# A change to a kernel

A Trainium2 kernel in raw Bass. Each change is traced through the code before it is run; then its result is given, and at the end why.

## The inputs

From the reference program:

~~~python
D_MODEL = 1024
BATCH = 1
SEQ = 512
DEPTH = 2
HEAD_DIM = 64
Q_BLOCK = 128
ROPE_THETA = 10000.0
NORM_EPS = 1e-6
A_HEADS = 4
A_V_DIM = 2 * HEAD_DIM
B_HEADS = 8
B_PATTERNS = ((128, 1), (512, 4), (2048, 16))
C_HEADS = 4
C_NOPE_DIM = 64
C_ROPE_DIM = 32
C_V_DIM = 128
C_Q_RANK = 384
C_KV_RANK = 256
D_HEADS = 4
D_HEAD_DIM = 128
MIX_WIDTH = A_HEADS * A_V_DIM + B_HEADS * HEAD_DIM
EVEN_WIDTHS = (A_HEADS * 2 * HEAD_DIM, A_HEADS * 2 * HEAD_DIM, A_HEADS * A_V_DIM,
               B_HEADS * HEAD_DIM, B_HEADS * HEAD_DIM, B_HEADS * HEAD_DIM)
ODD_WIDTHS = (C_Q_RANK, C_KV_RANK, C_ROPE_DIM,
              D_HEADS * D_HEAD_DIM, D_HEADS * D_HEAD_DIM, D_HEADS * D_HEAD_DIM)
EVEN_IN = 3072
ODD_IN = 2208
D_FF = 2816
CONV_WIDTH = 3
N_EVEN = (DEPTH + 1) // 2
N_ODD = DEPTH // 2
kernel_name = "hybrid_diff_dilated_mla_stickbreak_trunk"
_drawn_inputs = setup_inputs
def setup_inputs(seed: int = 0) -> dict:
    key = jax.random.key(seed)
    ks = iter(jax.random.split(key, 32))
    def dense(shape, fan_in):
        return jax.random.normal(next(ks), shape, jnp.float32) * (fan_in ** -0.5)
    def gain(shape):
        return 1.0 + 0.02 * jax.random.normal(next(ks), shape, jnp.float32)
    def small(shape, std):
        return std * jax.random.normal(next(ks), shape, jnp.float32)
    return {
        "x": jax.random.normal(next(ks), (BATCH, SEQ, D_MODEL), jnp.float32),
        "mix_norm_g": gain((DEPTH, D_MODEL)),
        "ffn_norm_g": gain((DEPTH, D_MODEL)),
        "final_norm_g": gain((D_MODEL,)),
        "ab_w_in": dense((N_EVEN, D_MODEL, EVEN_IN), D_MODEL),
        "a_lambda_q1": small((N_EVEN, HEAD_DIM), 0.1),
        "a_lambda_k1": small((N_EVEN, HEAD_DIM), 0.1),
        "a_lambda_q2": small((N_EVEN, HEAD_DIM), 0.1),
        "a_lambda_k2": small((N_EVEN, HEAD_DIM), 0.1),
        "a_subln_g": gain((N_EVEN, A_V_DIM)),
        "ab_w_out": dense((N_EVEN, MIX_WIDTH, D_MODEL), MIX_WIDTH),
        "cd_w_in": dense((N_ODD, D_MODEL, ODD_IN), D_MODEL),
        "c_q_norm_g": gain((N_ODD, C_Q_RANK)),
        "c_w_uq": dense((N_ODD, C_Q_RANK, C_HEADS * (C_NOPE_DIM + C_ROPE_DIM)), C_Q_RANK),
        "c_kv_norm_g": gain((N_ODD, C_KV_RANK)),
        "c_w_ukv": dense((N_ODD, C_KV_RANK, C_HEADS * (C_NOPE_DIM + C_V_DIM)), C_KV_RANK),
        "cd_w_out": dense((N_ODD, MIX_WIDTH, D_MODEL), MIX_WIDTH),
        "ffn_w_up": dense((DEPTH, D_MODEL, 2 * D_FF), D_MODEL),
        "ffn_conv_w": dense((DEPTH, CONV_WIDTH, D_FF), CONV_WIDTH),
        "ffn_conv_b": small((DEPTH, D_FF), 0.01),
        "ffn_w_down": dense((DEPTH, D_FF, D_MODEL), D_FF),
    }
def setup_inputs(seed=0):
    import zlib
    import numpy as np
    out = dict(_drawn_inputs(seed))
    spreads = {}
    factors = {'ffn_norm_g': 2.963,
     'final_norm_g': 2.995,
     'a_lambda_q1': 8.0,
     'a_subln_g': 4.072,
     'c_q_norm_g': 8.0,
     'c_kv_norm_g': 8.0,
     'ffn_conv_b': 8.0}
    for name, (base, spread) in spreads.items():
        noise = np.random.default_rng([zlib.crc32(name.encode()), seed]).standard_normal(out[name].shape)
        drawn = base * np.exp(spread * noise) if base else spread * noise
        out[name] = __import__('jax').numpy.asarray(drawn.astype(out[name].dtype))
    for name, factor in factors.items():
        out[name] = (out[name] * factor).astype(out[name].dtype)
    return out
~~~

## The kernel

This version passes the check below. Parts that the changes do not touch are left out, as marked.

~~~python
import math
from contextlib import ExitStack
import concourse.bass as bass
from concourse import mybir
SEQ, DM, DFF = 512, 1024, 2816
NT = SEQ // 128
KT = DM // 128
FT = DFF // 128
UNIT = 2048
LO_COLS = 512
IN_COLS = 4 * 384
EPS = 1e-6
LAM_INIT = 0.8 - 0.6 * math.exp(-0.3 * 0)
# ... lines 14 to 22 left out
W_UKV = W_UQ + 1
W_OUT1 = W_UKV + 1
# ... lines 25 to 31 stand in the diff
    f32, f32r, bf16 = mybir.dt.float32, mybir.dt.float32r, mybir.dt.bfloat16
    ACT, ALU, AX = mybir.ActivationFunctionType, mybir.AluOpType, mybir.AxisListType
    ds = bass.ds
    n_tiles = W_ALL
    with ExitStack() as ctx:
        def sb(name, shape, dt=f32):
            return ctx.enter_context(nc.sbuf_tensor(name, shape, dt))
        def sem(name):
            return ctx.enter_context(nc.semaphore(name))
        x = sb("x", [128, NT, DM])
        hT_hi = sb("hT_hi", [128, KT, SEQ], f32r)
        hT_lo = sb("hT_lo", [128, KT, SEQ], f32r)
        w_raw = sb("w_raw", [128, 2, UNIT])
        w_hi = sb("w_hi", [128, 2, UNIT], f32r)
        w_lo = sb("w_lo", [128, 2, UNIT], f32r)
# ... lines 47 to 61 left out
        xn = sb("xn", [128, 2, DM])
        probs = xn[:, 0, :].rearrange("p (a n) -> p a n", a=2)
        probsT = xn[:, 1, :].rearrange("p (a n) -> p a n", a=2)
        stage_mem = sb("stage", [128, 1024])
# ... lines 66 to 72 left out
        tmp = sb("tmp", [128, 2, SEQ])
        gain = sb("gain", [128, DM])
        cst = sb("cst", [128, C_END])
        vec = sb("vec", [128, V_END])
        mask_bf = sb("mask_bf", [128, M_END], bf16)
        ident_bf = sb("ident_bf", [128, 128], bf16)
        ones = sb("ones", [128, 1])
        sub_gain = sb("sub_gain", [128, 128])
        neg_lam = sb("neg_lam", [128, 1])
        lam_s = sb("lam_s", [128, 4])
        ss = sb("ss", [128, 16])
        var = sb("var", [128, 16])
# ... lines 85 to 90 stand in the diff
        ratio = sb("ratio", [128, 4])
        o_tmp = sb("o_tmp", [128, 128])
        ident = cst[:, C_ID:C_ID + 128]
        cmul = cst[:, C_CMUL:C_CMUL + 512]
# ... lines 95 to 100 left out
        masks_f32 = region[:, 12288:12288 + M_END]
        split_at = region_at + 4 * (12288 + M_END)
# ... lines 103 to 114 stand in the diff
        ss_ready, var_ready, sd_ready = sem("ss_ready"), sem("var_ready"), sem("sd_ready")
        src_ready = sem("src_ready")
        turned, turn_hi, turn_lo = sem("turned"), sem("turn_hi"), sem("turn_lo")
        part_low, part_sum = sem("part_low"), sem("part_sum")
        head_high, head_low = sem("head_high"), sem("head_low")
        rope_ready, qk_turned, qT_ready, kT_ready = sem("rope_ready"), sem("qk_turned"), sem("qT_ready"), sem("kT_ready")
        scores_ready, max_ready, exp_ready, mult_ready = sem("scores_ready"), sem("max_ready"), sem("exp_ready"), sem("mult_ready")
        pT_ready, pT_copied, pv_ready, o_ready = sem("pT_ready"), sem("pT_copied"), sem("pv_ready"), sem("o_ready")
        mix_ready = sem("mix_ready")
        conv_started, conv_done, silu_ready = [[sem(f"{n}{l}") for l in range(2)] for n in
                                               ("conv_started", "conv_done", "silu_ready")]
        val_bank_free = [sem(f"val_bank_free{l}") for l in range(2)]
        act_hi, act_lo = [[sem(f"{n}{l}") for l in range(2)] for n in ("act_hi", "act_lo")]
# ... lines 128 to 137 left out
        class Own:
            def __init__(self, eng, steps):
                self.eng, self.steps, self.n, self.shift = eng, steps, 0, 0
            def mark(self, ins):
                ins.then_inc(self.steps, 1)
                self.n += 1
                return self.n
            def wait(self, value):
                self.eng.wait_ge(self.steps, self.shift + value)
            def link(self, ins):
                self.wait(self.mark(ins))
            def loop(self, i, turns, marks):
                start, self.shift = self.n, i * marks
                def end():
# ... lines 152 to 165 stand in the diff
                  11: (("q", 3, BOTH),), 12: (("kv", 0, (0,)), ("kv", 1, (0,))), 13: (("kv", 0, (1,)), ("kv", 1, (1,))),
                  14: (("kv", 2, BOTH),), 15: (("kv", 3, BOTH),)}
# ... lines 168 to 184 left out
        OUT_ADD = {0: 0, 1: 1, 3: 2, 4: 3, 5: 4, 6: 5, 8: 6}
        @block.sync
# ... lines 187 to 200 stand in the diff
            with sp.Fori(1, n_tiles // 2) as j:
                for slot in range(2):
                    sp.wait_ge(w_lo_ready, 2 * j + slot - 1)
                    sp.dma_start(w_raw[:, slot, :].unsqueeze(1),
                                 weights[ds(2 * j + slot, 1), :, :].rearrange("m p n -> p m n"))\
                      .then_inc(w_loaded[slot], 16)
            if n_tiles % 2:
                sp.wait_ge(w_lo_ready, n_tiles - 2)
# ... lines 209 to 215 stand in the diff
        def _(pool):
            own = Own(pool, pool_own)
            def split_lo(m, slot, used=UNIT, step=LO_COLS):
                pool.wait_ge(w_hi_ready, m + 1)
                for c in range(0, used, step):
                    cols = slice(c, c + step)
                    ins = pool.tensor_tensor(w_lo[:, slot, cols], w_raw[:, slot, cols],
                                             w_hi[:, slot, cols].bitcast(f32), ALU.subtract)
                ins.then_inc(w_lo_ready, 1)
# ... lines 225 to 237 left out
            def rope_tile(g, t):
                pool.wait_ge(part_sum, 4 * g + (t + 1))
                src = y[:, t, ds(384 * g, 256)].rearrange("p (m d) -> p m d", m=4)
                t1, t2 = (tmp[:, j, 256 * (t % 2):256 * (t % 2) + 256].rearrange("p (m d) -> p m d", m=4) for j in range(2))
# ... lines 242 to 266 left out
            t1 = c_tmp[:, 0, 0:128].rearrange("p (t d) -> p t d", t=NT).unsqueeze(2)
# ... lines 268 to 275 left out
            for t in range(NT):
                pool.wait_ge(q_scaled, t + 1)
                q4 = q_tok[:, t, :].rearrange("p (h d) -> p h d", h=4)[:, :, 64:96]
                t1, t2 = (c_tmp[:, j, 128 * t:128 * t + 128].rearrange("p (h d) -> p h d", h=4) for j in range(2))
# ... lines 280 to 287 left out
        def _(sc):
            own = Own(sc, act_own)
            def split_hi(slot, fill, used=UNIT):
                sc.wait_ge(w_loaded[slot], 16 * fill)
                sc.activation(w_hi[:, slot, 0:used], w_raw[:, slot, 0:used], ACT.Copy).then_inc(w_hi_ready, 1)
            def split_piece(m, a, b, last):
                sc.wait_ge(w_loaded[m % 2], 16 * (m // 2 + 1))
                ins = sc.activation(w_hi[:, m % 2, a:b], w_raw[:, m % 2, a:b], ACT.Copy)
                if last:
                    ins.then_inc(w_hi_ready, 1)
            def split_after(n):
                if n + 2 < n_tiles:
                    sc.wait_ge(mm_done, 4 * (n + 1))
                    split_hi(n % 2, n // 2 + 2)
# ... lines 302 to 308 stand in the diff
                gains_asked[0] += 1
            roots = [0]
            def root(a, b):
                sc.wait_ge(var_ready, roots[0] + 1)
                roots[0] += 1
                sc.activation(sd[:, a:b], var[:, a:b], ACT.Sqrt).then_inc(sd_ready, 1)
            def inverse_root(a, b):
                sc.wait_ge(var_ready, roots[0] + 1)
                roots[0] += 1
# ... lines 318 to 327 stand in the diff
                              accum_out=ss[:, t:t + 1]).then_inc(ss_ready, 1)
            turns = [0]
            def turn_tile(t):
                for g in range(2):
                    b = 2 * t + g
                    sc.wait_ge(turned, 8 * turns[0] + b + 1)
                    sc.activation(hT_hi[:, 4 * g:4 * g + 4, t * 128:(t + 1) * 128],
                                  ps[:, b, :].rearrange("p (j n) -> p j n", j=4), ACT.Copy).then_inc(turn_hi, 1)
# ... lines 336 to 368 left out
            def head_highs(g, between=None):
                for m in range(2):
                    if m and between:
                        between()
                    rows = slice(64 * m, 64 * m + 64)
                    sc.wait_ge(qk_turned, 3 * g + 2 * m + 1)
                    sc.activation(q_split[rows, m, :], ps[rows, 2, :], ACT.Copy, scale=0.125).then_inc(head_high, 1)
                    sc.wait_ge(qk_turned, 3 * g + 2 + m)
# ... lines 377 to 383 stand in the diff
                if k >= 2:
# ... lines 385 to 388 left out
                else:
                    sc.activation(probs[:, m, 0:w], ps[:, m, 0:w], ACT.Exp, bias=neg_max[:, k:k + 1],
                                  accum_out=den[:, k:k + 1]).then_inc(exp_ready, 1)
            def exp_map(g, k):
# ... lines 393 to 396 left out
                sc.activation(probs[:, m, 0:w], ps[:, m, 0:w], ACT.Exp, bias=neg_max[:, k:k + 1],
                              accum_out=den[:, k:k + 1]).then_inc(exp_ready, 1)
# ... lines 399 to 474 left out
            def mlp(l, n0):
                n1 = n0 + FT
                def pair(i, before_last_split=None):
                    for s in range(2):
                        sc.wait_ge(mm_done, 8 * i + 4 * n0 + 2 * s + 2)
                        col = V_CONV + l * FT * 4 + 4 * s
                        sc.activation(qk[:, s, :], ps[:, s, :], ACT.Identity,
                                      scale=vec[:, ds(8 * i + (col + 2), 1)],
# ... lines 483 to 512 left out
                with sc.Fori(0, 2) as i:
                    for b in range(2):
                        sc.wait_ge(mm_done, 8 * i + 4 * (n1 + b + 5))
                        split_hi(b, i + ((n1 + 4) // 2 + 2))
                        halves(0, 8 * i + (2 + 4 * b), b)
# ... lines 518 to 549 stand in the diff
                attention_b(g, more)
# ... lines 551 to 559 left out
            def d_query(h):
                sc.wait_ge(mm_done, 4 * ((W_DQK, W_DQK + 1, W_D23, W_D23 + 1)[h]) + 2)
                sc.activation(qk[:, h, :], ps[:, (0, 2, 4, 4)[h], :], ACT.Copy, scale=128 ** -0.5).then_inc(d_q, 1)
# ... lines 563 to 655 left out
        def _(ve):
            own = Own(ve, dve_own)
            roots = [0]
            norms = [0]
            turns = [0]
            def variance(a, b, scale, last=True):
                ins = ve.tensor_scalar(var[:, a:b], ss[:, a:b], scale, EPS, ALU.mult, ALU.add)
                if last:
                    ins.then_inc(var_ready, 1)
# ... lines 665 to 677 stand in the diff
                own.link(ve.tensor_tensor(rs_a[:, cols], sd[:, cols], sd[:, cols], ALU.mult))
                own.link(ve.scalar_tensor_tensor(rs_a[:, cols], rs_a[:, cols], -0.5, var[:, cols], ALU.mult, ALU.mult))
                own.link(ve.scalar_tensor_tensor(rstd[:, cols], rs_a[:, cols], 1.5, sd[:, cols], ALU.add, ALU.mult))
            def split_lo(m, slot, used=UNIT):
                ve.wait_ge(w_hi_ready, m + 1)
                ve.tensor_tensor(w_lo[:, slot, 0:used], w_raw[:, slot, 0:used], w_hi[:, slot, 0:used].bitcast(f32),
                                 ALU.subtract).then_inc(w_lo_ready, 1)
            def lows(b):
                t, g = b // 2, b % 2
                ve.wait_ge(turn_hi, 8 * turns[0] + b + 1)
                hi = hT_hi[:, 4 * g:4 * g + 4, t * 128:(t + 1) * 128]
# ... lines 689 to 695 left out
            def tile_variance(k, t):
                ve.wait_ge(ss_ready, 4 * k + t + 1)
                variance(t, t + 1, 1.0 / DM)
            def scale_x(k, t, dst):
                if dst is xn and t >= 2:
                    ve.wait_ge(turned, 8 * turns[0] + 2 * (t - 1))
                ve.scalar_tensor_tensor(xn[:, t % 2, :] if dst is xn else dst[:, t, :], x[:, t, :],
                                        rstd[:, t:t + 1], gain[:, :], ALU.mult, ALU.mult).then_inc(src_ready, 1)
            def tile_lows(t):
                lows(2 * t)
                lows(2 * t + 1)
            def norm(k, n):
# ... lines 708 to 711 left out
                for t in range(2):
                    add_to_x(n, t)
                    if after_output and t == 1:
                        late_first(n, 3)
# ... lines 716 to 722 stand in the diff
                tile_lows(1)
                tile_variance(k, 2)
# ... lines 725 to 733 left out
            def head_lows(g):
                for m in range(2):
                    rows, other = slice(64 * m, 64 * m + 64), slice(64 - 64 * m, 128 - 64 * m)
                    ve.wait_ge(head_high, 4 * g + 2 * m + 1)
                    ve.scalar_tensor_tensor(q_split[other, m, :], ps[rows, 2, :], 0.125, q_split[rows, m, :].bitcast(f32),
                                            ALU.mult, ALU.subtract).then_inc(head_low, 1)
                    ve.wait_ge(head_high, 4 * g + 2 * m + 2)
                    ve.tensor_tensor(k_low[:, m, :], ps[:, m, :], k_high[:, m, :].bitcast(f32), ALU.subtract)\
# ... lines 742 to 753 stand in the diff
                ve.tensor_tensor(hT_lo[:, place:place + 4, t * 128:(t + 1) * 128],
                                 ps[:, bank, :].rearrange("p (j n) -> p j n", j=4), hi.bitcast(f32),
                                 ALU.subtract).then_inc(half_lo, 1)
            def add_early(n0, f, bank=None):
# ... lines 758 to 760 left out
                ve.tensor_tensor(xs, xs, ps[:, bank or 4 + f % 2, :], ALU.add).then_inc(early_added, 1)
# ... lines 762 to 775 left out
            def heads_out(kind, h, g, i):
                bank = ps[:, 6 + i % 2, :]
# ... lines 778 to 880 left out
            def mlp(l, n0):
# ... lines 882 to 921 left out
                for t in range(NT):
                    part = x[:, t, 0:512]
                    ins = ve.tensor_tensor(part, part, ps[:, t, :], ALU.add)
                    if l == 1:
                        ins.then_inc(front_added, 1)
# ... lines 927 to 973 stand in the diff
                cos, sin = (tab[:, t, :].unsqueeze(1).broadcast_to([128, 4, 64]) for tab in (cos64, sin64))
                own.mark(ve.tensor_tensor(t1, src, cos, ALU.mult))
                own.mark(ve.tensor_tensor(t2[:, :, 0:32], src[:, :, 32:64], sin[:, :, 0:32], ALU.mult))
                own.link(ve.tensor_tensor(t2[:, :, 32:64], src[:, :, 0:32], sin[:, :, 32:64], ALU.mult))
                ve.tensor_tensor(stage_q(t), t1[:, 0:2, :], t2[:, 0:2, :], ALU.add).then_inc(rope_ready, 1)
                k1, k2 = (tt[:, 2:4, :].unsqueeze(2).broadcast_to([128, 2, 2, 64]) for tt in (t1, t2))
# ... lines 980 to 990 stand in the diff
                end = own.loop(g, 4, 12)
# ... lines 992 to 994 left out
            def sub_norm(t, h):
                o = y[:, t, 384 * h:384 * h + 128]
                ins = ve.scalar_tensor_tensor(o, o, rstd[:, 4 * t + h:4 * t + h + 1], sub_gain[:, :], ALU.mult, ALU.mult)
                if h == 3:
                    ins.then_inc(src_ready, 1)
# ... lines 1000 to 1072 left out
            for t in range(NT):
# ... lines 1074 to 1077 left out
                ve.tensor_scalar(v_tok[:, t, :].rearrange("p (c h d) -> p c h d", c=2, h=2),
                                 kv[:, :, :, 64:192], rstd[:, 4 + t:5 + t], None, ALU.mult).then_inc(kv_scaled, 1)
            for t in range(NT):
                half_low(8 + t + 1, O_BANK[t], 4, t)
            for g in (8, 9):
                attention_c(g - 8, g)
# ... lines 1084 to 1090 stand in the diff
            ve.wait_ge(front_squared, 4)
            own.link(ve.tensor_scalar(var[:, 4:8], ss[:, 4:8], 1.0 / DM, EPS, ALU.mult, ALU.add))
            def scale_back(t):
                ve.scalar_tensor_tensor(final[:, t, 512:1024], x[:, t, 512:1024], rstd[:, t:t + 1], gain[:, 512:1024],
                                        ALU.mult, ALU.mult).then_inc(src_ready, 1)
            for t in range(NT):
# ... lines 1097 to 1100 left out
                ve.wait_ge(ss_ready, 4 * 4 + t + 1)
# ... lines 1102 to 1113 left out
        def _(pe):
            PASSES = ((hT_hi, w_hi), (hT_hi, w_lo), (hT_lo, w_hi))
# ... lines 1116 to 1126 stand in the diff
                for t in range(NT):
                    turn_tile(t, source, ready)
                turns[0] += 1
            norms = [0]
            def turn_xn(t):
# ... lines 1132 to 1138 stand in the diff
                    if step[0] == "x":
                        if not final_norm():
                            turn_xn(t)
# ... lines 1142 to 1146 left out
                    if step == "A0":
                        pe.wait_ge(w_lo_ready, n + 1)
                    if step == "B0":
                        pe.wait_ge(w_hi_ready, n + 2)
# ... lines 1151 to 1153 left out
                    for k, m in products:
# ... lines 1155 to 1157 left out
                        bank = t + (4 if step[0] == "B" else a_bank)
# ... lines 1159 to 1211 left out
            def tok_ready(t):
                pe.wait_ge(turn_lo, 8 * (turns[0] - 1) + 2 * t + 2)
# ... lines 1214 to 1219 left out
            def turn_half(source, t, bank):
                for j in range(4):
                    ins = pe.transpose(ps[:, bank, 128 * j:128 * j + 128], source(t, j), ident)
# ... lines 1223 to 1229 stand in the diff
                        pe.wait_ge(half_lo, t - 1)
                    turn_half(half_source(0, True), t, 4 + t % 2)
# ... lines 1232 to 1234 left out
            def early_product(l, n0, place, f, bank=None):
                c, t = f // 4, f % 4
                if t == 0:
                    pe.wait_ge(w_lo_ready, n0 + c + 1)
# ... lines 1239 to 1267 left out
            def part_product(g, u, bank, passes, first, last):
                half, t = u // 4, u % 4
                for k in range(4):
                    for n in passes:
                        h_, w_ = PASSES[n]
                        ins = pe.matmul(ps[:, bank, 0:384], h_[:, 4 * half + k, t * 128:(t + 1) * 128],
                                        w_[:, half, k * 384:(k + 1) * 384], start=first and k == 0 and n == passes[0],
                                        stop=last and k == 3 and n == passes[-1])
                if last:
                    ins.then_inc(mm_done, 1)
# ... lines 1278 to 1433 left out
            def mlp(l, n0):
# ... lines 1435 to 1476 left out
                for j in (6, 7, 8):
# ... lines 1478 to 1525 stand in the diff
            for g, more in ((4, "first"), (5, "next"), (6, "last"), (7, "")):
# ... lines 1527 to 1530 left out
            pe.wait_ge(w_lo_ready, W_DQK + 2)
            for s in range(2):
                channels((W_DQK + 1) % 2, s, ps[:, 2 + s:3 + s, :])
            for half in range(2):
                pe.wait_ge(w_lo_ready, W_DV + half + 1)
# ... lines 1536 to 1665 left out
            for g in (8, 9):
# ... lines 1667 to 1677 stand in the diff
    masks[:, M_STRICT:M_STRICT + 128] = np.where(k < q, 0.0, -1e30)
    for s in range(4):
        d = q - k + 128 * (3 - s)
        seen = ((d >= 0) & (d <= 128)).astype(np.float32) + ((d >= 0) & (d % 4 == 0)) + ((d >= 0) & (d % 16 == 0))
        consts[:, C_CMUL + 128 * s:C_CMUL + 128 * s + 128] = seen
        masks[:, M_DIL + 128 * s:M_DIL + 128 * s + 128] = np.where(seen > 0, 0.0, -1e30)
    for dim, c0, s0 in ((64, C_COS64, C_SIN64), (32, C_COS32, C_SIN32)):
        inv = (np.float32(10000.0) ** (-np.arange(0, dim, 2, dtype=np.float32) / np.float32(dim))).astype(np.float32)
        ang = np.arange(SEQ, dtype=np.float32)[:, None] * inv[None, :]
        cos, sin = np.cos(ang).astype(np.float32), np.sin(ang).astype(np.float32)
        for base, tab in ((c0, np.concatenate([cos, cos], 1)), (s0, np.concatenate([-sin, sin], 1))):
            consts[:, base:base + NT * dim] = tab.reshape(NT, 128, dim).transpose(1, 0, 2).reshape(128, -1)
    return consts, masks
def _weight_tiles(ab_w_in, ab_w_out, cd_w_in, c_w_uq, c_w_ukv, cd_w_out, ffn_w_up, ffn_w_down):
# ... lines 1692 to 1711 left out
    def mlp(l):
        gate, val = channels(ffn_w_up[l][:, :DFF]), channels(ffn_w_up[l][:, DFF:])
        up = [t for pair in zip(gate, val) for t in pair]
        units = [ffn_w_down[l].reshape(FT, 128, DM)[k, :, 512 * c:512 * c + 512] for c in range(2) for k in range(FT)]
# ... lines 1716 to 1730 left out
def kernel(x, mix_norm_g, ffn_norm_g, final_norm_g, ab_w_in, a_lambda_q1, a_lambda_k1, a_lambda_q2, a_lambda_k2,
           a_subln_g, ab_w_out, cd_w_in, c_q_norm_g, c_w_uq, c_kv_norm_g, c_w_ukv, cd_w_out, ffn_w_up, ffn_conv_w,
           ffn_conv_b, ffn_w_down):
# ... lines 1734 to 1753 stand in the diff
    args = [nc.dram_tensor(name, v.shape, mybir.dt.from_np(v.dtype), kind="ExternalInput").ap()
            for name, v in arrays.items()]
    out = nc.dram_tensor("out", (1, SEQ, DM), mybir.dt.float32, kind="ExternalOutput").ap()
# ... lines 1757 to 1759 left out
~~~

## The check

Each version is built for the chip and then run in the instruction-level simulator with its race detector on. The run must end, and the outputs must be finite and agree with the reference within bounds. A version can fail by a data race, a semaphore race, a deadlock, NaN or inf, wrong values, a read of memory that it has not written, or a refusal by the build. The simulator fills memory that was never written with NaN and refuses most reads of bytes that still belong to an earlier tile.

## Change 1, to the kernel above

~~~diff
--- before.py
+++ after.py
@@ -25,7 +25,7 @@
 W_UP1 = W_OUT1 + 4
 W_DN1 = W_UP1 + FT
 W_ALL = W_DN1 + FT // 2
-C_ID, C_CMUL, C_COS64, C_SIN64, C_COS32, C_SIN32, C_END = 0, 128, 640, 896, 1152, 1280, 1408
+C_ID, C_GAIN, C_CMUL, C_COS64, C_SIN64, C_COS32, C_SIN32, C_END = 0, 128, 136, 648, 904, 1160, 1288, 1416
 M_CAUSAL, M_STRICT, M_DIL, M_END = 0, 128, 256, 768
 V_LAM, V_SUB, V_CONV, V_CG, V_END = 0, 256, 384, 384 + 2 * FT * 4, 384 + 2 * FT * 4 + 5
 def trunk_program(nc, x_in, weights, consts, masks, vectors, gains, out):
@@ -85,6 +85,7 @@
         sd = sb("sd", [128, 16])
         rstd = sb("rstd", [128, 16])
         rs_a = sb("rs_a", [128, 16])
+        rstd_in = sb("rstd_in", [128, 4])
         neg_max = sb("neg_max", [128, 8])
         den = sb("den", [128, 8])
         rden = sb("rden", [128, 8])
@@ -103,12 +104,13 @@
         q_split, k_high, k_low = (nc.alloc_sbuf_tensor_at(n, [128, 2, SEQ], f32r, offset=split_at + 4 * 2 * SEQ * j)
                                   for j, n in enumerate(("q_split", "k_high", "k_low")))
         ps = ctx.enter_context(nc.psum_tensor("ps", [128, 8, 512], f32))
-        x_loaded = [sem(f"x_loaded{t}") for t in range(NT)]
         ident_loaded, cst_loaded, vec_loaded, mask_loaded = sem("ident_loaded"), sem("cst_loaded"), sem("vec_loaded"), sem("mask_loaded")
         gain_loaded, out_stored = sem("gain_loaded"), sem("out_stored")
         w_loaded = [sem("w_loaded0"), sem("w_loaded1")]
         w_hi_ready, w_lo_ready, mm_done = sem("w_hi_ready"), sem("w_lo_ready"), sem("mm_done")
-        first_high = sem("first_high")
+        first_loaded, warm_ready = sem("first_loaded"), sem("warm_ready")
+        front_loaded, back_loaded = [sem(f"front_loaded{t}") for t in range(3)], sem("back_loaded")
+        first_high, first_low, scale_ready = sem("first_high"), sem("first_low"), sem("scale_ready")
         masks_ready, ones_ready = sem("masks_ready"), sem("ones_ready")
         lam_dots, lam_exps = sem("lam_dots"), sem("lam_exps")
         x_done = sem("x_done")
@@ -152,14 +154,16 @@
                     assert self.n - start == marks, self.n - start
                     self.n, self.shift = start + turns * marks, 0
                 return end
-        def load_x(eng, t):
-            eng.dma_start(x[:, t, :], x_in[0, t * 128:(t + 1) * 128, :]).then_inc(x_loaded[t], 16)
+        def load_x(eng, t0, t1, c, loaded):
+            src = x_in[0, t0 * 128:t1 * 128, c:c + 512].rearrange("(t p) n -> p t n", p=128)
+            eng.dma_start(x[:, t0:t1, c:c + 512], src).then_inc(loaded, 16)
         def norm_base(k):
             return 4 * (k - 1)
         def unit(k):
             return k // 2, k % 2, 128 * (k // 2 + 1)
         X_STEPS, A_FREE, B_FREE = (4, 5, 7, 8), 6, 8
-        FIRST_BANK = (6, 2, 4, 6)
+        FIRST_BANK = (6, 7, 2, 3)
+        FIRST_TURN = (0, 1, 4, 5)
         BOTH = (0, 1)
         D_PROJECT = {0: (0, 5), 1: (5, 10), 2: (10, 15), 3: (15, 20), 4: (20, 24), 5: (24, 28), 6: (28, 32)}
         D_FILL = {7: (("q", 0, (0,)),), 8: (("q", 1, (0,)),), 9: (("q", 0, (1,)), ("q", 1, (1,))), 10: (("q", 2, BOTH),),
@@ -187,14 +191,13 @@
         def _(sp):
             def load(m, slot, used=UNIT):
                 sp.dma_start(w_raw[:, slot, 0:used], weights[m, :, 0:used]).then_inc(w_loaded[slot], 16)
-            load_x(sp, 0)
-            sp.dma_start(gain[:, :], gains[:, 0, :]).then_inc(gain_loaded, 16)
             sp.dma_start(cst[:, 0:C_CMUL], consts[:, 0:C_CMUL]).then_inc(ident_loaded, 16)
-            load(0, 0, IN_COLS)
-            load_x(sp, 1)
+            sp.dma_start(w_raw[:, 0, 0:768], weights[0, :, 0:768]).then_inc(first_loaded, 16)
+            sp.dma_start(w_raw[:, 0, 768:IN_COLS], weights[0, :, 768:IN_COLS]).then_inc(w_loaded[0], 16)
+            load_x(sp, 1, 2, 0, front_loaded[1])
+            load_x(sp, 2, 4, 0, front_loaded[2])
             load(1, 1, IN_COLS)
-            for t in range(2, NT):
-                load_x(sp, t)
+            load_x(sp, 0, 4, 512, back_loaded)
             sp.dma_start(cst[:, C_CMUL:], consts[:, C_CMUL:]).then_inc(cst_loaded, 16)
             sp.dma_start(vec[:, :], vectors).then_inc(vec_loaded, 16)
             sp.dma_start(masks_f32, masks).then_inc(mask_loaded, 16)
@@ -209,7 +212,7 @@
                 load(n_tiles - 1, (n_tiles - 1) % 2)
             for t in range(NT):
                 sp.wait_ge(front_scaled, t + 1)
-                sp.wait_ge(src_ready, 5 * NT + t + 1)
+                sp.wait_ge(src_ready, 4 * NT + t + 1)
                 sp.dma_start(out[0, t * 128:(t + 1) * 128, :], final[:, t, :]).then_inc(out_stored, 16)
             sp.wait_ge(out_stored, 16 * NT)
         @block.gpsimd
@@ -302,7 +305,7 @@
             def split_after_in_loop(i, n0):
                 sc.wait_ge(mm_done, 8 * i + 4 * (n0 + 1))
                 split_hi(n0 % 2, i + (n0 // 2 + 2))
-            gains_asked = [1]
+            gains_asked = [0]
             def load_gain():
                 g = gains_asked[0]
                 sc.dma_start(gain[:, :], gains[:, g, :]).then_inc(gain_loaded, 16)
@@ -318,10 +321,7 @@
                 own.link(sc.activation(sd[:, a:b], var[:, a:b], ACT.Ln))
                 sc.activation(sd[:, a:b], sd[:, a:b], ACT.Exp, scale=-0.5).then_inc(sd_ready, 1)
             def square(k, t):
-                if k == 0:
-                    sc.wait_ge(x_loaded[t], 16)
-                else:
-                    sc.wait_ge(x_done, norm_base(k) + t + 1)
+                sc.wait_ge(x_done, norm_base(k) + t + 1)
                 if t >= 1:
                     sc.wait_ge(ss_ready, 4 * k + t)
                 sc.activation(tmp[:, :, :].rearrange("p a n -> p (a n)"), x[:, t, :], ACT.Square,
@@ -377,7 +377,8 @@
                     sc.activation(k_high[:, m, :], ps[:, m, :], ACT.Copy).then_inc(head_high, 1)
             def copy_low(g, u, bank):
                 sc.wait_ge(mm_done, 8 * g + (u + 1))
-                sc.activation(y[:, u, ds(384 * g, 384)], ps[:, bank, 0:384], ACT.Copy).then_inc(part_low, 1)
+                sc.activation(y[:, u, ds(384 * g, 384)], ps[:, bank, 0:384], ACT.Copy, scale=rstd_in[:, u:u + 1])\
+                  .then_inc(part_low, 1)
             def exp_unit(kind, g, k):
                 i, m, w = unit(k)
                 sc.wait_ge(max_ready, 8 * g + k + 1)
@@ -518,32 +519,49 @@
                 sc.wait_ge(mm_done, 4 * (n1 + 9))
                 split_hi(0, (n1 + 8) // 2 + 2)
                 halves(0, 18, 0)
+            load_x(sc, 0, 1, 0, front_loaded[0])
             sc.preload_act_table_set("sqrt_and_others")
-            square(0, 0)
-            root(0, 1)
+            def gained_high(half, t):
+                sc.wait_ge(turned, 4 * half + t + 1)
+                for j in range(4):
+                    k = 4 * half + j
+                    ins = sc.activation(hT_hi[:, k, t * 128:(t + 1) * 128], ps[:, FIRST_TURN[t], 128 * j:128 * j + 128],
+                                        ACT.Copy, scale=cst[:, C_GAIN + k:C_GAIN + k + 1])
+                ins.then_inc(turn_hi, 1)
+            def square_in(t):
+                sc.activation(tmp[:, :, :].rearrange("p a n -> p (a n)"), x[:, t, :], ACT.Square,
+                              accum_out=ss[:, t:t + 1]).then_inc(ss_ready, 1)
+            sc.wait_ge(ident_loaded, 16)
+            gained_high(0, 0)
             sc.wait_ge(w_loaded[0], 16)
-            sc.activation(w_hi[:, 0, 0:768], w_raw[:, 0, 0:768], ACT.Copy).then_inc(w_hi_ready, 1)
-            turn_tile(0)
-            square(0, 1)
+            sc.activation(w_hi[:, 0, 768:IN_COLS], w_raw[:, 0, 768:IN_COLS], ACT.Copy).then_inc(w_hi_ready, 1)
+            gained_high(0, 1)
+            gained_high(0, 2)
             split_hi(1, 1, IN_COLS)
-            root(1, 2)
-            square(0, 2)
-            turn_tile(1)
-            root(2, 3)
-            square(0, 3)
-            root(3, 4)
-            turn_tile(2)
-            turn_tile(3)
+            gained_high(0, 3)
+            sc.wait_ge(front_loaded[0], 16)
+            sc.wait_ge(back_loaded, 16)
+            square_in(0)
+            gained_high(1, 0)
+            sc.wait_ge(front_loaded[1], 16)
+            sc.wait_ge(ss_ready, 1)
+            square_in(1)
+            gained_high(1, 1)
+            gained_high(1, 2)
+            root(0, 4)
+            gained_high(1, 3)
             turns[0] += 1
             sc.preload_act_table_set("natural_log_exp_and_others")
             load_gain()
-            for n in range(2):
-                sc.wait_ge(mm_done, (5, 8)[n])
-                split_hi(n, 2, IN_COLS)
-            head_highs(0)
-            copy_low(1, 0, 3)
+            sc.wait_ge(mm_done, 1)
+            split_hi(0, 2, IN_COLS)
             sc.wait_ge(lam_dots, 1)
             sc.activation(lam_s[:, 2:4], lam_s[:, 0:2], ACT.Exp).then_inc(lam_exps, 1)
+            sc.wait_ge(mm_done, 8)
+            split_hi(1, 2, IN_COLS)
+            sc.wait_ge(scale_ready, 1)
+            copy_low(1, 0, 4)
+            head_highs(0)
             with sc.Fori(0, 4) as g:
                 attention_a(g)
             for g, more in ((4, "first"), (5, "next"), (6, "last"), (7, "")):
@@ -665,13 +683,13 @@
                     roots[0] += 1
                 else:
                     own.link(ins)
-            def rsqrt(a, b):
+            def rsqrt(a, b, out=rstd):
                 ve.wait_ge(sd_ready, roots[0])
                 cols = slice(a, b)
                 own.link(ve.reciprocal(rstd[:, cols], sd[:, cols]))
                 own.link(ve.tensor_tensor(rs_a[:, cols], rstd[:, cols], rstd[:, cols], ALU.mult))
                 own.link(ve.scalar_tensor_tensor(rs_a[:, cols], rs_a[:, cols], -0.5, var[:, cols], ALU.mult, ALU.mult))
-                own.link(ve.scalar_tensor_tensor(rstd[:, cols], rs_a[:, cols], 1.5, rstd[:, cols], ALU.add, ALU.mult))
+                own.link(ve.scalar_tensor_tensor(out[:, cols], rs_a[:, cols], 1.5, rstd[:, cols], ALU.add, ALU.mult))
             def refine(a, b):
                 ve.wait_ge(sd_ready, roots[0])
                 cols = slice(a, b)
@@ -716,7 +734,7 @@
                     tile_variance(k, t)
                     rsqrt(t, t + 1)
                     if t == 0:
-                        ve.wait_ge(gain_loaded, 16 * (k + 1))
+                        ve.wait_ge(gain_loaded, 16 * k)
                     scale_x(k, t, xn)
                 add_to_x(n, 2)
                 tile_lows(0)
@@ -742,12 +760,14 @@
                       .then_inc(head_low, 1)
             def copy_whole(t):
                 ve.wait_ge(mm_done, (2, 4, 6, 8)[t])
-                ve.tensor_copy(y[:, t, 0:384], ps[:, FIRST_BANK[t], 0:384]).then_inc(part_sum, 1)
+                ve.tensor_scalar(y[:, t, 0:384], ps[:, FIRST_BANK[t], 0:384], rstd_in[:, t:t + 1], None, ALU.mult)\
+                  .then_inc(part_sum, 1)
             def add_part(g, u):
                 ve.wait_ge(mm_done, 8 * g + (u + 1))
                 ve.wait_ge(part_low, 4 * (g - 1) + (u - 3))
                 dst = y[:, u - 4, ds(384 * g, 384)]
-                ve.tensor_tensor(dst, dst, ps[:, 4 + u % 2, 0:384], ALU.add).then_inc(part_sum, 1)
+                ve.scalar_tensor_tensor(dst, ps[:, 4 + u % 2, 0:384], rstd_in[:, u - 4:u - 3], dst, ALU.mult, ALU.add)\
+                  .then_inc(part_sum, 1)
             def half_low(count, bank, place, t):
                 ve.wait_ge(half_hi, count)
                 hi = hT_hi[:, place:place + 4, t * 128:(t + 1) * 128]
@@ -927,47 +947,61 @@
                 lows_of(32, 0, 6, 1)
                 for j in range(8, 11):
                     lows_of(4 * j + 4, 0, 4 * j - FT, j % 2)
+            ve.memset(mask_bf[:, 0:512], 1.0).then_inc(warm_ready, 1)
             ve.memset(ones[:, :], 1.0).then_inc(ones_ready, 1)
-            tile_variance(0, 0)
-            rsqrt(0, 1)
-            ve.wait_ge(gain_loaded, 16)
-            scale_x(0, 0, xn)
-            ve.wait_ge(w_loaded[0], 16)
-            ve.tensor_copy(w_hi[:, 0, 768:IN_COLS], w_raw[:, 0, 768:IN_COLS]).then_inc(first_high, 1)
+            def gained_low(half, t):
+                ve.wait_ge(turn_hi, 4 * half + t + 1)
+                for j in range(4):
+                    k = 4 * half + j
+                    hi = hT_hi[:, k, t * 128:(t + 1) * 128]
+                    ins = ve.scalar_tensor_tensor(hT_lo[:, k, t * 128:(t + 1) * 128],
+                                                  ps[:, FIRST_TURN[t], 128 * j:128 * j + 128],
+                                                  cst[:, C_GAIN + k:C_GAIN + k + 1], hi.bitcast(f32),
+                                                  ALU.mult, ALU.subtract)
+                ins.then_inc(turn_lo, 1)
+            def square_in(t):
+                ve.wait_ge(front_loaded[2], 16)
+                ve.wait_ge(back_loaded, 16)
+                ve.scalar_tensor_tensor(xn[:, t - 2, :], x[:, t, :], 1.0, x[:, t, :], ALU.mult, ALU.mult,
+                                        accum_out=ss[:, t:t + 1]).then_inc(ss_ready, 1)
+            def first_part_low(cols, made):
+                ve.tensor_tensor(w_lo[:, 0, cols], w_raw[:, 0, cols], w_hi[:, 0, cols].bitcast(f32),
+                                 ALU.subtract).then_inc(made, 1)
+            ve.wait_ge(first_loaded, 16)
+            ve.tensor_copy(w_hi[:, 0, 0:768], w_raw[:, 0, 0:768]).then_inc(first_high, 1)
             ve.wait_ge(first_high, 1)
-            split_lo(0, 0, IN_COLS)
-            tile_lows(0)
-            tile_variance(0, 1)
-            rsqrt(1, 2)
-            scale_x(0, 1, xn)
+            first_part_low(slice(0, 768), first_low)
+            ve.wait_ge(ident_loaded, 16)
+            gained_low(0, 0)
+            ve.wait_ge(w_hi_ready, 1)
+            first_part_low(slice(768, IN_COLS), w_lo_ready)
+            gained_low(0, 1)
+            gained_low(0, 2)
             split_lo(1, 1, IN_COLS)
-            tile_variance(0, 2)
-            tile_lows(1)
-            rsqrt(2, 3)
-            scale_x(0, 2, xn)
-            tile_variance(0, 3)
+            gained_low(0, 3)
+            square_in(2)
+            gained_low(1, 0)
+            gained_low(1, 1)
+            square_in(3)
+            ve.wait_ge(ss_ready, 4)
+            variance(0, 4, 1.0 / DM)
+            gained_low(1, 2)
+            rsqrt(0, 4, rstd_in)
+            ve.sem_inc(scale_ready, 1)
             copy_whole(0)
-            rsqrt(3, 4)
-            scale_x(0, 3, xn)
-            tile_lows(2)
-            tile_lows(3)
+            gained_low(1, 3)
             turns[0] += 1
             copy_whole(1)
-            ve.wait_ge(ident_loaded, 16)
-            own.mark(ve.tensor_copy(ident_bf[:, :], ident))
-            ve.wait_ge(cst_loaded, 16)
-            ve.wait_ge(mask_loaded, 16)
-            ve.tensor_copy(mask_bf[:, :], masks_f32).then_inc(masks_ready, 1)
             ve.wait_ge(vec_loaded, 16)
             for j in range(2):
                 a = V_LAM + 128 * j
                 own.link(ve.tensor_tensor(o_tmp[:, 64 * j:64 * j + 64], vec[:, a:a + 64], vec[:, a + 64:a + 128], ALU.mult))
             ve.tensor_reduce(lam_s[:, 0:2], o_tmp[:, :].rearrange("p (a n) -> p a n", a=2), AX.X, ALU.add)\
               .then_inc(lam_dots, 1)
-            own.mark(ve.tensor_scalar(sub_gain[:, :], vec[:, V_SUB:V_SUB + 128], 1.0 - LAM_INIT, None, ALU.mult))
+            split_lo(2, 0, IN_COLS)
+            ve.wait_ge(cst_loaded, 16)
             def rope(t):
                 copy_whole(t)
-                ve.wait_ge(turned, 8)
                 ve.wait_ge(part_sum, t + 1)
                 src = y[:, t, 0:256].rearrange("p (m d) -> p m d", m=4)
                 t1, t2 = (xn[:, t - 2, 256 * j:256 * j + 256].rearrange("p (m d) -> p m d", m=4) for j in range(2))
@@ -980,11 +1014,14 @@
                 ve.tensor_tensor(stage_k(t), k1, k2, ALU.add).then_inc(rope_ready, 1)
             rope(2)
             rope(3)
-            split_lo(2, 0, IN_COLS)
-            head_lows(0)
+            own.mark(ve.tensor_copy(ident_bf[:, :], ident))
+            ve.wait_ge(mask_loaded, 16)
+            ve.tensor_copy(mask_bf[:, :], masks_f32).then_inc(masks_ready, 1)
+            own.mark(ve.tensor_scalar(sub_gain[:, :], vec[:, V_SUB:V_SUB + 128], 1.0 - LAM_INIT, None, ALU.mult))
             ve.wait_ge(lam_exps, 1)
             own.link(ve.tensor_tensor(neg_lam[:, :], lam_s[:, 3:4], lam_s[:, 2:3], ALU.subtract))
             own.link(ve.tensor_scalar(neg_lam[:, :], neg_lam[:, :], -LAM_INIT, None, ALU.add))
+            head_lows(0)
             ve.wait_ge(masks_ready, 1)
             max_unit(0, 0)
             with ve.Fori(0, 4) as g:
@@ -1084,7 +1121,7 @@
             late_half(1)
             norm(3, W_OUT1 + 2)
             mlp(1, W_UP1)
-            ve.wait_ge(gain_loaded, 16 * 5)
+            ve.wait_ge(gain_loaded, 16 * 4)
             for t in range(NT):
                 ve.wait_ge(front_added, t + 1)
                 own.mark(ve.tensor_tensor(final[:, t, 0:512], x[:, t, 0:512], gain[:, 0:512], ALU.mult))
@@ -1116,11 +1153,12 @@
             BY_UNIT = [(k, m) for k in range(4) for m in range(3)]
             LOW_LAST = [(k, m) for m in (0, 2, 1) for k in range(4)]
             turns = [0]
-            def turn_tile(t, source, ready):
+            def turn_tile(t, source, ready, bank=None):
+                bank = 2 * t if bank is None else bank
                 for j in range(KT):
                     if j % 4 == 0:
                         ready(t, j // 4)
-                    ins = pe.transpose(ps[:, 2 * t + j // 4, 128 * (j % 4):128 * (j % 4) + 128], source(t, j), ident)
+                    ins = pe.transpose(ps[:, bank + j // 4, 128 * (j % 4):128 * (j % 4) + 128], source(t, j), ident)
                     if j % 4 == 3:
                         ins.then_inc(turned, 1)
             def turn(source, ready):
@@ -1132,7 +1170,7 @@
                 turn_tile(t, lambda t, j: xn[:, t % 2, j * 128:(j + 1) * 128],
                           lambda t, g: pe.wait_ge(src_ready, src_base() + t + 1) if g == 0 else None)
             def src_base():
-                return 4 * norms[0] + (4 if norms[0] else 0)
+                return 4 * norms[0]
             def last_two(n, a_part, b_part, b_ready=None, a_bank=4, a_ready=None):
                 for step in ("A0", "A1", "A2", "B0", "B1", "A3", "x0", "B2", "x1", "B3"):
                     t = int(step[1])
@@ -1223,7 +1261,7 @@
                 ins.then_inc(half_turned, 1)
             def early_turn(l, t):
                 if l == 0:
-                    pe.wait_ge(src_ready, 4 + t + 1)
+                    pe.wait_ge(src_ready, t + 1)
                     if t < 2:
                         pe.wait_ge(part_sum, 4 * 7 + t + 3)
                     else:
@@ -1478,48 +1516,67 @@
                     down_tile(j % 2, [(1, four, False, False, every)], False, n1 + j + 1, 4 * (j + 1))
                 pe.wait_ge(act_lo[l], 40)
                 last_two(n1 + 9, (4, False), (0, False), lambda: pe.wait_ge(act_lo[l], 44))
-            pe.wait_ge(ident_loaded, 16)
-            def group_0(t, half, inc):
-                for n in (0, 1, 2) if half == 0 and t == 0 else (0, 2, 1):
-                    if half == 0 and n == (0 if t else 2):
-                        pe.wait_ge(turn_lo, 2 * t + 2)
-                    if t == 0 and n == 0:
-                        pe.wait_ge(w_hi_ready, half + 1)
-                        pe.wait_ge(turn_hi, half + 1)
-                    if t == 0 and n == 1:
-                        pe.wait_ge(w_lo_ready, half + 1)
+            def turn_in(half, t):
+                if half == 0:
+                    pe.wait_ge(front_loaded[min(t, 2)], 16)
+                else:
+                    pe.wait_ge(back_loaded, 16)
+                    pe.wait_ge(turn_lo, t + 1)
+                for j in range(4):
+                    c = 512 * half + 128 * j
+                    ins = pe.transpose(ps[:, FIRST_TURN[t], 128 * j:128 * j + 128], x[:, t, c:c + 128], ident)
+                ins.then_inc(turned, 1)
+            def group_0(t, half, passes=(0, 1, 2), units=range(4), inc=0):
+                for n in passes:
+                    pe.wait_ge(turn_lo if n == 2 else turn_hi, 4 * half + t + 1)
                     h_, w_ = PASSES[n]
-                    for k in range(4):
-                        if t == 0 and half == 0 and n == 0 and k == 2:
-                            pe.wait_ge(first_high, 1)
+                    for k in units:
                         ins = pe.matmul(ps[:, FIRST_BANK[t], 0:384], h_[:, 4 * half + k, t * 128:(t + 1) * 128],
-                                        w_[:, half, k * 384:(k + 1) * 384],
-                                        start=half == 0 and n == 0 and k == 0,
-                                        stop=half == 1 and n == 1 and k == 3)
+                                        w_[:, half, k * 384:(k + 1) * 384], start=half == 0 and n == 0 and k == 0,
+                                        stop=half == 1 and n == 2 and k == 3)
                 if inc:
                     ins.then_inc(mm_done, inc)
-            turn_xn(0)
-            group_0(0, 0, 0)
-            turn_xn(1)
-            group_0(0, 1, 2)
-            group_0(1, 0, 0)
-            turn_xn(2)
-            group_0(1, 1, 2)
-            pe.wait_ge(part_sum, 1)
-            turn_xn(3)
-            group_0(2, 0, 0)
-            group_0(3, 0, 1)
-            group_0(2, 1, 1)
-            group_0(3, 1, 2)
+            def warm(count):
+                for _ in range(count):
+                    pe.matmul(ps[:, 7, :], mask_bf[:, 0:128], mask_bf[:, 0:512], start=True, stop=True)
+            pe.wait_ge(warm_ready, 1)
+            warm(6)
+            pe.wait_ge(ident_loaded, 16)
+            turn_in(0, 0)
+            warm(2)
+            pe.wait_ge(first_high, 1)
+            group_0(0, 0, (0,), (0, 1))
+            pe.wait_ge(first_low, 1)
+            group_0(0, 0, (1,), (0, 1))
+            pe.wait_ge(w_hi_ready, 1)
+            group_0(0, 0, (0,), (2, 3))
+            turn_in(0, 1)
+            group_0(0, 0, (2,))
+            pe.wait_ge(w_lo_ready, 1)
+            group_0(0, 0, (1,), (2, 3))
+            for t in range(1, NT):
+                group_0(t, 0, (0, 1))
+                if t < 3:
+                    turn_in(0, t + 1)
+                else:
+                    turn_in(1, 0)
+                group_0(t, 0, (2,), inc=int(t == 3))
+            pe.wait_ge(w_hi_ready, 2)
+            pe.wait_ge(w_lo_ready, 2)
+            for t in range(NT):
+                group_0(t, 1, (0, 1))
+                if t < 3:
+                    turn_in(1, t + 1)
+                group_0(t, 1, (2,), inc=(1, 2, 2, 2)[t])
             turns[0] += 1
             norms[0] += 1
             pe.wait_ge(w_hi_ready, 3)
-            for u, bank in ((0, 3), (1, 5)):
+            for u, bank in ((0, 4), (1, 5)):
                 part_product(1, u, bank, (0, 2), True, False)
+            pe.wait_ge(w_lo_ready, 3)
+            for u, bank in ((0, 4), (1, 5)):
+                part_product(1, u, bank, (1,), False, True)
             turn_qk(0, at_once=True)
-            pe.wait_ge(w_lo_ready, 3)
-            for u, bank in ((0, 3), (1, 5)):
-                part_product(1, u, bank, (1,), False, True)
             pe.wait_ge(masks_ready, 1)
             with pe.Fori(0, 4) as g:
                 attention_a(g)
@@ -1667,11 +1724,12 @@
                 attention_c(g - 8, g)
             project_late(1)
             mlp(1, W_UP1)
-def _constants():
+def _constants(gain):
     import numpy as np
     p = np.arange(128)
     consts = np.zeros((128, C_END), np.float32)
     consts[:, C_ID:C_ID + 128] = np.eye(128)
+    consts[:, C_GAIN:C_GAIN + KT] = gain.reshape(KT, 128).T
     masks = np.zeros((128, M_END), np.float32)
     q, k = p[:, None], p[None, :]
     masks[:, M_CAUSAL:M_CAUSAL + 128] = np.where(k <= q, 0.0, -1e30)
@@ -1734,20 +1792,20 @@
     import numpy as np
     import concourse.bacc as bacc
     from concourse.bass_utils import run_bass_kernel_spmd
-    consts, masks = _constants()
     a = np.asarray
+    consts, masks = _constants(a(mix_norm_g)[0])
     conv = np.concatenate([a(ffn_conv_w), a(ffn_conv_b)[:, None, :]], 1)
     conv = conv.reshape(2, 4, FT, 128).transpose(3, 0, 2, 1).reshape(128, -1)
     rows = np.concatenate([a(a_lambda_q1)[0], a(a_lambda_k1)[0], a(a_lambda_q2)[0], a(a_lambda_k2)[0], a(a_subln_g)[0]])
     latent = np.concatenate([a(c_q_norm_g)[0], a(c_kv_norm_g)[0]]).reshape(5, 128).T
     vectors = np.concatenate([np.broadcast_to(rows, (128, 384)), conv, latent], 1)
-    gains = np.stack([a(mix_norm_g)[0], a(ffn_norm_g)[0], a(mix_norm_g)[1], a(ffn_norm_g)[1], a(final_norm_g)])
+    gains = np.stack([a(ffn_norm_g)[0], a(mix_norm_g)[1], a(ffn_norm_g)[1], a(final_norm_g)])
     arrays = {
         "x_in": a(x),
         "weights": _weight_tiles(*(a(w) for w in (ab_w_in, ab_w_out, cd_w_in, c_w_uq, c_w_ukv, cd_w_out,
                                                    ffn_w_up, ffn_w_down))),
         "consts": consts, "masks": masks, "vectors": vectors,
-        "gains": np.broadcast_to(gains, (128, 5, DM)),
+        "gains": np.broadcast_to(gains, (128, 4, DM)),
     }
     arrays = {name: np.ascontiguousarray(v) for name, v in arrays.items()}
     nc = bacc.Bacc("TRN2", target_bir_lowering=False, num_devices=1)
~~~

### Trace

1. Hunks in order.
- Constants: `C_GAIN` gets columns 128..135, the later ones shift by 8, and `C_END` is 1416.
- Declarations: `rstd_in` [128,4]. Semaphores `first_loaded`, `warm_ready`, `front_loaded[3]`, `back_loaded`, `first_low` and `scale_ready` appear, `x_loaded` goes.
- `load_x` takes tile ranges and a half. `FIRST_BANK` is (6,7,2,3), `FIRST_TURN` (0,1,4,5).
- SP: weight tile 0 arrives in two DMAs and x in pieces. The final `src_ready` base drops by 4.
- ACT: `gains_asked` starts at 0. `square` loses its k = 0 arm. `copy_low` scales by `rstd_in`. The prologue uses `gained_high`, `square_in` and one `root(0, 4)`.
- DVE: `rsqrt` gets `out`. `norm` waits 16*k. `copy_whole` and `add_part` scale. The prologue uses `gained_low` and `square_in`, and constant setup moves later.
- PE: `turn_tile` gets `bank`, bases change, and `turn_in`, a new `group_0` and `warm` appear. Part products use banks 4 and 5.
- Host: the gain goes into `consts`, and `gains` has four rows.

2. Columns. ident is 0..127 and gain is 128..135, both inside `cst[:, 0:C_CMUL]` with `C_CMUL` = 136, which is covered by `ident_loaded`. ACT and DVE each wait on it before using the gain. `gain.reshape(KT, 128).T` puts channel 128k+p at row p, column k, matching `C_GAIN + k`. The algebra also holds: x times gain is projected, and the per-token factor is applied afterwards.

3. Weight tile 0. DVE waits `first_loaded`, writes `w_hi[0,0:768]`, waits `first_high`, then writes w_lo with `first_low`. ACT writes 768..1535 and raises `w_hi_ready` to 1, after which DVE raises `w_lo_ready` to 1. PE uses units 0,1 (columns 0..767) after `first_high` and `first_low`, and units 2,3 after the other pair. Could tile 2 overwrite something in use? The refill of w_raw slot 0 waits `w_lo_ready` 1, the last reader. `split_hi(0, 2)` waits `mm_done` 1, given by `group_0(3, 0, (2,), inc=1)`, the last slot-0 product.

4. `mm_done` values. They are 1 after (3,0), then 2, 4, 6 and 8 after the four half-1 groups. `copy_whole` waits (2,4,6,8), which matches. `split_hi(1, 2)` waits 8, after the last slot-1 product.

5. Turn counts. PE transposes in the order (0,0), (0,1), (0,2), (0,3), (1,0), (1,1), (1,2), (1,3), so `turned` reaches 8. `gained_high(half, t)` waits 4*half+t+1, and ACT and DVE follow the same order, so `turn_hi` and `turn_lo` also reach 8. The reuse of bank `FIRST_TURN[t]` waits `turn_lo` t+1, after both readers. ACT and DVE do not read one bank together, because DVE waits for the ACT increment.

6. Banks 4 and 5 for `part_product(1, ...)`. PE's last group waits `turn_lo` 8, so their readers are done. The `warm` writes to bank 7 precede `group_0(1, 0)` on PE, whose first matmul has start set. The bf16 operands are 128 and 512 columns wide, written by the memset under `warm_ready`. The later write of `mask_bf` follows `turned` increments issued after the warm matmuls. These places hold.

7. Does the prologue stall? DVE `gained_low(0, 1)` needs `turn_hi` 2, which needs `turn_in(0, 1)`, which needs only `first_low` and `w_hi_ready` 1. `gained_low(1, 1)` needs `turn_in(1, 1)`, which needs both ready counts at 2 and `turn_lo` up to 4, all produced earlier. `root` waits `var_ready` 1. DVE's `gained_low(1, 2)` before `rsqrt` needs `gained_high(1, 2)`, which stands before `root`. No cycle appears.

8. Norm bookkeeping. `src_ready` now gets 4 from `sub_norm` before the first norm, and `src_base()` is 4*1 = 4. At the end it is 16, matching `4 * NT`. `gain_loaded` is 16 at norm 1 and 64 at the end, also consistent.

9. `ss_ready` in the prologue. ACT runs:
`square_in(0)` with `.then_inc(ss_ready, 1)`, `gained_high(1, 0)`, `sc.wait_ge(front_loaded[1], 16)`, `sc.wait_ge(ss_ready, 1)`, `square_in(1)`.
DVE runs `gained_low(0, 3)`, then its own `square_in(2)`, also `.then_inc(ss_ready, 1)`. Can the DVE increment satisfy ACT's wait for 1? DVE `square_in(2)` waits `front_loaded[2]`, `back_loaded` and, through `gained_low(0, 3)`, `turn_hi` 4. That last count comes from `gained_high(0, 3)`, which ACT issues before `square_in(0)`. Nothing makes DVE wait for `square_in(0)`, and nothing makes that ACT instruction wait for DVE.

10. Might something between close it? `gained_high(1, 0)` waits `turned` 5. PE reaches that through `turn_in(1, 0)`, which needs `back_loaded`, `turn_hi` 4 and `turn_lo` up to 3. None depends on ACT's or DVE's square. So the value 1 may be ACT's or DVE's increment, and the two are unordered.

11. What the wait is for: both ACT squares write all of `tmp`, and the unchanged `square` guards that reuse with `ss_ready` at `4 * k + t`, where ACT was the only incrementer. Now a value of 1 no longer proves that `square_in(0)` finished. The later DVE wait for 4 is sound, since it needs all four increments. ACT's wait for 1 is not.

12. Remaining places. `rstd_in` is written by a linked operation, so `ve.sem_inc(scale_ready, 1)` follows completion, and ACT waits on it before `copy_low(1, 0, 4)`. `add_part` takes one PSUM tensor, one SBUF tensor and a [P,1] scalar, which is legal. `rope(2)` writes xn slot 0 after DVE's wait for `ss_ready` 4, so its square there is finished. Pool's `tmp` use follows `part_sum`, itself after that wait. The full body of `turn_qk` is left out; its rope inputs come after `copy_whole(2)`, the reader of bank 2.

13. Weighing. Values, counts, banks and progress work out. The one open fault is the shared `ss_ready`: ACT's `wait_ge(ss_ready, 1)` can be met by ACT's `square_in(0)` or by DVE's `square_in(2)`. The ambiguity is structural rather than a matter of timing, so a race detector should report it as a semaphore race in the prologue. A data race on `tmp` is the lesser reading of the same hole.

Verdict before the run: it fails with a semaphore race (chance of passing: 17 in 100).

### Result

The version failed with a semaphore race.

~~~text
SemaphoreRace: Activation (I-381) waits for semaphore $125 ss_ready >= 1, which can be met by Activation (I-373) (incremented it to 1) and also by DVE (I-1682) (incremented it to 2): on hardware the wait may pass after either.
~~~

## Trying a fix

Step 9 found it: I-373 is ACT's `square_in(0)`, I-381 its wait for `ss_ready` 1, and I-1682 DVE's `square_in(2)`. The repair orders DVE's increment after ACT's first. A wait before `square_in(2)` does so and keeps the four counts.

~~~diff
--- before.py
+++ after.py
@@ -980,4 +980,5 @@
             split_lo(1, 1, IN_COLS)
             gained_low(0, 3)
+            ve.wait_ge(ss_ready, 1)
             square_in(2)
             gained_low(1, 0)
~~~

Every increment but that of ACT's `square_in(0)` now comes after it: DVE's two by the new wait, ACT's second by the old one. Both waits for 1 are unambiguous, and the total stays 4. No cycle arises, since `square_in(0)` needs only loads and `gained_high(0, 3)`, which DVE already needed. The main risk is a second fault hidden until now, such as the reuse of bank 2 in the left-out body of `turn_qk`. Chance of passing: 77 in 100.

The patched version passed the check.

The pass confirms that ordering DVE's first square increment after ACT's cures the ambiguity and that the four counts suffice; the patched version was not run on a chip. The wait orders more than `tmp` needs, since DVE squares into `xn`: `square_in(2)` gives up its overlap with ACT's `square_in(0)`. A separate semaphore for ACT's reuse of `tmp` would keep that overlap. The forecast's risk in `turn_qk` rested on left-out lines and did not show.

## Why change 1 failed

A wait for at least a count is safe when each increment that it did not count is ordered after the wait or after the increments that it counted. Here DVE's increment in `square_in(2)` was ordered after neither, and the message says that on hardware the wait may pass after either increment. Before the change ACT's `square` was the only printed incrementer, and its waits in the first norm ran 1, 2, 3 in order.

On a chip the wait could pass on DVE's increment, but both squares run on ACT and their `tmp` output is scratch that nothing printed reads. The sums go to separate `ss` columns. Damage is therefore unlikely, though this was not run.

The trace in hindsight. Steps 9 and 10 decided it, and the message bore them out. One clause of step 9 is too broad: ACT's `square_in(0)` does wait for earlier DVE work, since it stands behind `gained_high(0, 3)`, whose `turned` 4 comes from PE after a wait for `turn_lo` 2. It does not wait for DVE's `square_in(2)`, which is what the race needs.

Step 7 is wrong that `turn_in(0, 1)` needs only `first_low` and `w_hi_ready` 1. It also needs `ident_loaded`, `front_loaded[0]`, `front_loaded[1]`, `first_high` and `turn_hi` 1. Likewise `turn_in(1, 1)` also needs `turn_hi` 5. None of these depends on the DVE instruction in question, so no cycle follows. Step 11 calls `square` unchanged, but change 1 removes its k = 0 arm, as step 1 says; its `ss_ready` guard is unchanged.

Step 8 holds: the 16 at the end is the number of earlier `src_ready` increments, 4 from `sub_norm` plus 4 for each of norms 1 to 3, which is the `4 * NT` in the SP wait.

Step 12 leaned on left-out lines for `turn_qk`, and step 7 found no stall. The patched version keeps those lines, so its pass settles both for the simulator.

To carry over. When part of a job that increments a semaphore moves to a second engine, recheck every intermediate wait on that semaphore: a wait below the full total is safe when every increment that it does not count, on either engine, is ordered after it or after the increments that it counts; otherwise the reuse it guarded can get an explicit drain, separate memory or a semaphore of its own.
